# A change to a kernel

A Trainium2 kernel in Tile. Each change is traced through the code before it is run; then its result is given, and at the end why.

## The inputs

From the reference program:

~~~python
D_MODEL = 1024
BATCH = 1
SEQ = 2048
DEPTH = 1
CHUNK = 64
QBLOCK = 128
MIX_WIDTH = D_MODEL
DIFF_HEADS = 4
DIFF_DH = 64
DIFF_VD = 2 * DIFF_DH
FOX_HEADS = 8
FOX_DH = 64
ROPE_THETA = 500000.0
ROPE_DIM = DIFF_DH // 4
D_FF = ((8 * D_MODEL // 3 + 255) // 256) * 256
EPS = 1e-5
NEG = -1e30
DIFF_QK_W = DIFF_HEADS * 2 * DIFF_DH
DIFF_V_W = DIFF_HEADS * DIFF_VD
FOX_W = FOX_HEADS * FOX_DH
PROJ_W = 2 * DIFF_QK_W + DIFF_V_W + 3 * FOX_W + FOX_HEADS
SPLITS = (DIFF_QK_W,
          2 * DIFF_QK_W,
          2 * DIFF_QK_W + DIFF_V_W,
          2 * DIFF_QK_W + DIFF_V_W + FOX_W,
          2 * DIFF_QK_W + DIFF_V_W + 2 * FOX_W,
          2 * DIFF_QK_W + DIFF_V_W + 3 * FOX_W)
kernel_name = "hybrid_diffattn_forgetting_attn_block"
_drawn_inputs = setup_inputs
def setup_inputs(seed: int = 0) -> dict:
    key = jax.random.key(seed)
    ks = jax.random.split(key, 16)
    f32 = jnp.float32
    nrm = lambda k, shp, s: jax.random.normal(k, shp, f32) * s
    return {
        "x": jax.random.normal(ks[0], (BATCH, SEQ, D_MODEL), f32),
        "norm1_g": 1.0 + nrm(ks[1], (DEPTH, D_MODEL), 0.02),
        "w_in": nrm(ks[2], (DEPTH, D_MODEL, PROJ_W), D_MODEL ** -0.5),
        "b_f": 3.0 + nrm(ks[3], (DEPTH, FOX_HEADS), 0.5),
        "lam_q1": nrm(ks[4], (DEPTH, DIFF_DH), 0.1),
        "lam_k1": nrm(ks[5], (DEPTH, DIFF_DH), 0.1),
        "lam_q2": nrm(ks[6], (DEPTH, DIFF_DH), 0.1),
        "lam_k2": nrm(ks[7], (DEPTH, DIFF_DH), 0.1),
        "subln_g": 1.0 + nrm(ks[8], (DEPTH, DIFF_VD), 0.02),
        "w_out": nrm(ks[9], (DEPTH, MIX_WIDTH, D_MODEL), MIX_WIDTH ** -0.5),
        "norm2_g": 1.0 + nrm(ks[10], (DEPTH, D_MODEL), 0.02),
        "w_gate": nrm(ks[11], (DEPTH, D_MODEL, D_FF), D_MODEL ** -0.5),
        "w_up": nrm(ks[12], (DEPTH, D_MODEL, D_FF), D_MODEL ** -0.5),
        "w_down": nrm(ks[13], (DEPTH, D_FF, D_MODEL), D_FF ** -0.5),
        "normf_g": 1.0 + nrm(ks[14], (D_MODEL,), 0.02),
    }
def setup_inputs(seed=0):
    import zlib
    import numpy as np
    out = dict(_drawn_inputs(seed))
    spreads = {}
    factors = {'lam_k1': 3.37, 'lam_q2': 3.594, 'subln_g': 5.005, 'norm2_g': 4.461, 'normf_g': 2.875}
    for name, (base, spread) in spreads.items():
        noise = np.random.default_rng([zlib.crc32(name.encode()), seed]).standard_normal(out[name].shape)
        drawn = base * np.exp(spread * noise) if base else spread * noise
        out[name] = __import__('jax').numpy.asarray(drawn.astype(out[name].dtype))
    for name, factor in factors.items():
        out[name] = (out[name] * factor).astype(out[name].dtype)
    return out
~~~

## The kernel

This version passes the check below. Parts that the changes do not touch are left out, as marked.

~~~python
import math
from contextlib import ExitStack
from functools import partial
import numpy as np
import concourse.bass as bass
import concourse.tile as tile
from concourse import mybir
from concourse.masks import make_identity
from concourse._compat import with_exitstack
F32 = mybir.dt.float32
F32R = mybir.dt.float32r
BF16 = mybir.dt.bfloat16
AF = mybir.ActivationFunctionType
ALU = mybir.AluOpType
PSUM = bass.MemoryType.PSUM
P = 128
S = 2048
D = 1024
DK = D // P
NT = S // P
NCH = S // 512
DH = 64
VD = 128
NDIFF = 4
NFOX = 8
ROPE = 16
THETA = 500000.0
FF = 2816
NF = FF // P
PW = 3080
EPS = 1e-5
NEG = -1e30
# ... lines 33 to 39 stand in the diff
FIN_F = 3
FIN2_D = 3
SQ = 9
# ... lines 43 to 50 stand in the diff
LOOK_D = 3.25
OVER_F = 1.0
OVER_D = 0.5
LAM_INIT = 0.8 - 0.6 * math.exp(0.0)
O_DQ, O_DK, O_DV, O_FQ, O_FK, O_FV = 0, 512, 1024, 1536, 2048, 2560
@with_exitstack
def block_kernel(
    ctx: ExitStack,
    tc: tile.TileContext,
    x: bass.AP,
    norm1_g: bass.AP,
    w_e: bass.AP,
    w_t: bass.AP,
    b_f: bass.AP,
    lam_q1: bass.AP,
    lam_k1: bass.AP,
    lam_q2: bass.AP,
    lam_k2: bass.AP,
    subln_g: bass.AP,
    w_out: bass.AP,
    norm2_g: bass.AP,
    w_gate: bass.AP,
    w_up: bass.AP,
    w_down: bass.AP,
    normf_g: bass.AP,
    rope: bass.AP,
    out: bass.AP,
# ... lines 78 to 84 stand in the diff
    dram = ctx.enter_context(tc.tile_pool(name="dram", bufs=1, space=bass.MemoryType.DRAM))
    def f32(ap):
        return ap.bitcast(F32)
    ident = const.tile([P, P], F32, name="ident")
    make_identity(nc, ident)
    identb = const.tile([P, P], BF16, name="identb")
    nc.vector.tensor_copy(identb, ident)
    causal = const.tile([P, P], BF16, name="causal")
    nc.vector.memset(causal, 0.0)
    nc.gpsimd.affine_select(
        out=causal, in_=causal, pattern=[[-1, P]], base=0, channel_multiplier=1,
        compare_op=ALU.is_ge, fill=NEG,
    )
    chunked = const.tile([P, 64], BF16, name="chunked")
    nc.vector.memset(chunked, 0.0)
    nc.vector.memset(chunked[0:64, :], NEG)
    mhalf = const.tile([P, 8], F32, name="mhalf")
    nc.vector.memset(mhalf, -0.5)
    gcol = const.tile([P, 2, DK], F32, name="gcol")
    sublnb = const.tile([P, VD], F32, name="sublnb")
    neglam = const.tile([P, 1], F32, name="neglam")
    fq_d = [dram.tile([8, 2, DH, 2, 256], F32, name=f"fq_d{g}") for g in range(4)]
    fk_d = [dram.tile([2, P, S], F32, name=f"fk_d{g}") for g in range(4)]
    dq_d = dram.tile([8, 8, DH, 2, 256], F32, name="dq_d")
    dk_d = dram.tile([2, 8 * DH, S], F32, name="dk_d")
    dv_d = dram.tile([S, NDIFF, VD], F32, name="dv_d")
# ... lines 111 to 116 stand in the diff
    def split_psum(hi, lo, ps):
        nc.scalar.copy(hi, ps)
        nc.vector.tensor_sub(lo, ps, f32(hi))
    with ExitStack() as c1:
        raw = c1.enter_context(tc.tile_pool(name="rawA", bufs=3))
        hpool = c1.enter_context(tc.tile_pool(name="hT", bufs=1))
        wp = c1.enter_context(tc.tile_pool(name="wA", bufs=14))
        cA = c1.enter_context(tc.tile_pool(name="cA", bufs=1))
        psT = c1.enter_context(tc.tile_pool(name="psTA", bufs=2, space=PSUM))
        psM = c1.enter_context(tc.tile_pool(name="psMA", bufs=6, space=PSUM))
        def slot(shape, dt, name):
            return wp.tile(shape, dt, name=name, tag="w4k")
        hTh, hTl = [], []
        for c in range(NCH):
            hTh.append(hpool.tile([P, DK, 512], F32R, name=f"hTh{c}"))
            hTl.append(hpool.tile([P, DK, 512], F32R, name=f"hTl{c}"))
        def load_x(t):
            xt = slot([P, D], F32, "xt")
            nc.sync.dma_start(out=xt, in_=x[t * P:(t + 1) * P, :])
            return xt
        def norm(xt, on_act):
            ss = small.tile([P, 1], F32, name="ss")
            r = small.tile([P, 1], F32, name="rstd")
            if on_act:
                s2 = small.tile([P, 2], F32, name="s2")
                for h in range(2):
                    pj = psM.tile([P, 512], F32, name="psM")
                    nc.scalar.activation(pj, xt[:, h * 512:(h + 1) * 512], AF.Square, accum_out=s2[:, h:h + 1])
                nc.vector.tensor_add(ss, s2[:, 0:1], s2[:, 1:2])
                rstd_of(r, ss, 1)
                nc.scalar.activation(xt, xt, AF.Copy, scale=r)
            else:
                sq = slot([P, D], F32, "sq")
                nc.vector.tensor_tensor_reduce(sq, xt, xt, 1.0, 0.0, ALU.mult, ALU.add, ss)
                rstd_of(r, ss, 1)
                nc.vector.tensor_scalar(xt, xt, r, None, ALU.mult)
        def norm_two(rows):
            rs = []
            for xt in rows:
                ss = small.tile([P, 1], F32, name="ss")
                r = small.tile([P, 1], F32, name="rstd")
                s2 = small.tile([P, 2], F32, name="s2")
                pj = psM.tile([P, 512], F32, name="psM")
                nc.scalar.activation(pj, xt[:, 0:512], AF.Square, accum_out=s2[:, 0:1])
                sq = slot([P, 512], F32, "sqh")
                b = xt[:, 512:1024]
                nc.vector.tensor_tensor_reduce(sq, b, b, 1.0, 0.0, ALU.mult, ALU.add, s2[:, 1:2])
                nc.gpsimd.tensor_tensor(ss, s2[:, 0:1], s2[:, 1:2], ALU.add)
                rstd_of(r, ss, 1)
                rs.append(r)
            for xt, r in zip(rows, rs):
                nc.scalar.activation(xt[:, 0:512], xt[:, 0:512], AF.Copy, scale=r)
                nc.vector.tensor_scalar(xt[:, 512:1024], xt[:, 512:1024], r, None, ALU.mult)
        def turn(c, rows, k):
            ps = psT.tile([P, 512], F32, name="psT")
            for t4 in range(4):
                nc.tensor.transpose(ps[:, t4 * P:(t4 + 1) * P], rows[t4][:, k * P:(k + 1) * P], ident)
            nc.scalar.activation(hTh[c][:, k, :], ps, AF.Copy, scale=gcol[:, 0, k:k + 1])
            nc.vector.scalar_tensor_tensor(
                hTl[c][:, k, :], ps, gcol[:, 0, k:k + 1], f32(hTh[c][:, k, :]), ALU.mult, ALU.subtract)
        def turn_two(c, h, rows):
            hs = slice(h * 256, (h + 1) * 256)
            for k0 in range(0, DK, 2):
                ps = psT.tile([P, 512], F32, name="psT")
                for ki in range(2):
                    for i in range(2):
                        nc.tensor.transpose(ps[:, (2 * ki + i) * P:(2 * ki + i + 1) * P],
                                            rows[i][:, (k0 + ki) * P:(k0 + ki + 1) * P], ident)
                for ki in range(2):
                    k = k0 + ki
                    pv = ps[:, ki * 256:(ki + 1) * 256]
                    nc.scalar.activation(hTh[c][:, k, hs], pv, AF.Copy, scale=gcol[:, 0, k:k + 1])
                    nc.vector.scalar_tensor_tensor(
                        hTl[c][:, k, hs], pv, gcol[:, 0, k:k + 1], f32(hTh[c][:, k, hs]), ALU.mult, ALU.subtract)
        def raw_e(e):
            r = raw.tile([P, DK, P], F32, name="wraw", tag="wraw")
            nc.sync.dma_start(out=r, in_=w_e[e])
            return r
        def split_e(r):
            hi = slot([P, DK, P], F32R, "whi")
            lo = slot([P, DK, P], F32R, "wlo")
            nc.scalar.copy(hi, r)
            nc.vector.tensor_sub(lo, r, f32(hi))
            return hi, lo
        def load_e(e):
            return split_e(raw_e(e))
        def load_t(off, n):
            ws = []
            for k in range(DK):
                r = raw.tile([P, 520], F32, name="wraw2", tag="wraw")
                nc.sync.dma_start(out=r[:, 0:n], in_=w_t[k * P:(k + 1) * P, off:off + n])
                w = slot([P, 2, 520], F32R, "wt")
                nc.scalar.copy(w[:, 0, 0:n], r[:, 0:n])
                nc.vector.tensor_sub(w[:, 1, 0:n], r[:, 0:n], f32(w[:, 0, 0:n]))
                ws.append(w)
            return ws
        def mm3(ps, k, lh, ll, rh, rl):
            nc.tensor.matmul(ps, lh, rh, start=k == 0, stop=False)
            nc.tensor.matmul(ps, lh, rl, start=False, stop=False)
            nc.tensor.matmul(ps, ll, rh, start=False, stop=k == DK - 1)
        def e_major(w, c, ps=None, cs=slice(0, 512)):
            if ps is None:
                ps = psM.tile([P, 512], F32, name="psM")
            for k in range(DK):
                mm3(ps[:, cs], k, w[0][:, k, :], w[1][:, k, :], hTh[c][:, k, cs], hTl[c][:, k, cs])
            return ps
        def t_major(ws, t, lo, n):
            c, o = t // 4, (t % 4) * P
            ps = psM.tile([P, 512], F32, name="psM")
            for k in range(DK):
                mm3(ps[:, 0:n], k, hTh[c][:, k, o:o + P], hTl[c][:, k, o:o + P],
                    ws[k][:, 0, lo:lo + n], ws[k][:, 1, lo:lo + n])
# ... lines 229 to 244 left out
        rows = [load_x(0), load_x(1)]
# ... lines 246 to 248 left out
        ps = psM.tile([P, 512], F32, name="psM")
# ... lines 250 to 263 left out
        for c in range(NCH):
            nxt = [load_x(4 * c + 4 + i) for i in range(4)] if c + 1 < NCH else None
            for e in range(4):
# ... lines 267 to 275 left out
                hl = slot([P, 2, 512], F32R, "hl")
# ... lines 277 to 290 left out
        nxt = w4_
        for e in range(4):
            w = nxt
            if e < 3:
                nxt = load_e(5 + e)
            else:
                wt = load_t(0, 520)
            for c in range(NCH):
                ps = e_major(w, c)
                hl = slot([P, 2, 512], F32R, "hl")
# ... lines 301 to 316 left out
        nc.scalar.activation(es, es, AF.Exp, scale=-1.0)
# ... lines 318 to 320 left out
        def forget_sums():
# ... lines 322 to 324 left out
            for c in range(NCH):
                ps = psT.tile([P, 512], F32, name="psT")
                for t4 in range(4):
                    nc.tensor.transpose(ps[0:NFOX, t4 * P:(t4 + 1) * P], zs[:, c * 4 + t4, :], ident)
                cs = slot([NFOX, 512], F32, "cs")
# ... lines 330 to 342 left out
        nxt = load_e(10)
        for c in range(NCH):
# ... lines 345 to 360 left out
            for i in range(2):
                hl = slot([P, 2, 512], F32R, "hl")
# ... lines 363 to 365 left out
        for e in range(6):
            w = nxt
            if e < 5:
                nxt = load_e(11 + e)
            else:
                wt = load_t(520, 512)
            for c in range(NCH):
                ps = e_major(w, c)
                hl = slot([P, 2, 512], F32R, "hl")
                split_psum(hl[:, 0, :], hl[:, 1, :], ps)
                put = put_queries if e < 3 else put_comps
# ... lines 377 to 382 left out
    with ExitStack() as c2:
        def pool(name, bufs):
            return c2.enter_context(tc.tile_pool(name=name, bufs=bufs, reuse_waits="tile"))
        kp, qp, cp, sq, vp = pool("kp", 3), pool("qp", 3), pool("cp", 6), pool("sq", SQ), pool("vp", 3)
        sp, pt, ob, zp = pool("sp", SP), pool("pt", PT), pool("ob", 2), pool("zp", 1)
        psS = c2.enter_context(tc.tile_pool(name="psS", bufs=4, space=PSUM, reuse_waits="tile"))
        psP = c2.enter_context(tc.tile_pool(name="psP", bufs=3, space=PSUM, reuse_waits="tile"))
        psO = c2.enter_context(tc.tile_pool(name="psO", bufs=1, space=PSUM, reuse_waits="tile"))
# ... lines 391 to 401 left out
        def load_group(g, b, later=None):
            cols = slice(b * 1024, (b + 1) * 1024)
            ks = kp.tile([P, 2, 1024], F32R, name="ks")
            kh, kl = (dk_d[i][g * P:(g + 1) * P, cols] if g < NDIFF else fk_d[g - NDIFF][i][:, cols] for i in range(2))
# ... lines 406 to 410 left out
            rows = slice(b * 8, (b + 1) * 8)
# ... lines 412 to 426 left out
        def values_of(g, rows):
            if g >= NDIFF:
                h = (g - NDIFF) * 2
                v = vp.tile([P, 8, 256], F32R, name="v", tag="v")
                src = fv_d[:, h:h + 2].rearrange("(t p) h c d -> p t (h c d)", p=P)[:, rows]
# ... lines 432 to 436 left out
        def begin(g, j, n):
# ... lines 438 to 440 left out
            src = (dq_d[2 * g:2 * g + 2, j] if g < NDIFF else fq_d[g - NDIFF][j]).rearrange("m r h t -> r m (h t)")
# ... lines 442 to 446 left out
        def scores(u, s):
# ... lines 448 to 454 left out
            st = [None, None]
            for m in range(2):
                u.p[s, m] = [(lo, hi, (sq if m or u.n < FIRST else sp).tile([P, 1024], F32, name="p_sb")) for lo, hi in halves]
            for a, cw in chunks:
                pss = [psS.tile([P, 512], F32, name="psS") for _ in range(2)]
                mw = max(cw, 256)
                ks, _, cks = u.kv[a // 1024]
                cols = slice(a % 1024, a % 1024 + mw)
                last = a + cw == w
# ... lines 464 to 471 left out
                for m in range(2):
                    lo, hi, pt_ = [e for e in u.p[s, m] if e[0] <= a < e[1]][0]
                    ov = pt_[:, a - lo:a - lo + cw]
                    if fox:
                        mx = small.tile([P, 1], F32, name="mx", bufs=8)
# ... lines 477 to 480 left out
                    else:
                        mx = small.tile([P, 1], F32, name="mx", bufs=8)
# ... lines 483 to 490 left out
            def expo(m, i):
                lo, hi, pt_ = u.p[s, m][i]
                pv = pt_[:, 0:hi - lo]
                acc = u.l[:, 1 - s, m:m + 1] if nh == 1 else lp[:, i, m:m + 1]
# ... lines 495 to 509 left out
        def p_of(u, s, m, kt):
            a = kt * P
            lo, hi, t = [e for e in u.p[s, m] if e[0] <= a < e[1]][0]
# ... lines 513 to 525 left out
        def values(u):
# ... lines 527 to 531 left out
            def pv(m, kt, i, th):
                st, sp_ = count[0] == 0, count[0] == total - 1
# ... lines 534 to 555 left out
            def end(osb):
                mo = ob.tile([P, 2, VD], F32, name="mo")
                po = psP.tile([P, 2, 2, P], F32, name="po", tag="psP")
# ... lines 559 to 569 left out
                else:
                    for s in range(2):
                        nc.tensor.transpose(po[:, 1 - s, 0, :], osb[:, 0, s * P:(s + 1) * P], ident)
                    ss = small.tile([P, 2], F32, name="oss")
                    le = small.tile([P, 2], F32, name="ole")
                    for s in range(2):
                        nc.scalar.activation(mo[:, s, :], po[:, s, 0, :], AF.Square, accum_out=ss[:, s:s + 1])
                    nc.gpsimd.tensor_tensor(le, u.l[:, :, 0], u.l[:, :, 0], ALU.mult)
                    nc.gpsimd.tensor_scalar(le, le, EPS, 0.0, ALU.mult, ALU.add)
                    nc.gpsimd.tensor_scalar(ss, ss, 1.0 / VD, 0.0, ALU.mult, ALU.add)
                    nc.gpsimd.tensor_tensor(ss, ss, le, ALU.add)
                    nc.gpsimd.tensor_tensor(ss, ss, mhalf[:, 0:2], ALU.pow)
                    late.append((clock[0] + FIN2_D, u.n, 1, partial(scaled, mo, po, ss)))
                    return
                store(mo)
            def scaled(mo, po, ss):
                for s in range(2):
                    nc.scalar.activation(mo[:, s, :], po[:, s, 0, :], AF.Copy, scale=ss[:, s:s + 1])
                nc.gpsimd.tensor_tensor(mo, mo, sublnb.unsqueeze(1).broadcast_to([P, 2, VD]), ALU.mult)
                store(mo)
            def store(mo):
                c0 = u.g * VD if u.g < NDIFF else NDIFF * VD + (u.g - NDIFF) * VD
                rows = mix_d[2 * u.j * P:(2 * u.j + 2) * P, c0:c0 + VD].rearrange("(b p) c -> p b c", p=P)
                nc.gpsimd.dma_start(out=rows, in_=mo)
            step = 0
            for k0 in range(0, nk, 2):
                for m in range(nm):
                    ps = psP.tile([P, 512], F32, name="ps", tag="psP")
                    lastg = k0 == nk - 2
                    for i in range(2):
                        for s in range(2):
                            if lastg and i == 1 and s == 1:
                                continue
                            nc.tensor.transpose(
                                ps[:, (2 * i + s) * P:(2 * i + s + 1) * P],
                                p_of(u, s, m, k0 + i), ident)
# ... lines 606 to 612 left out
                    if fox:
                        hi = th[:, 0].rearrange("p a b -> p (a b)")[:, 0:n]
                        lo = th[:, 1].rearrange("p a b -> p (a b)")[:, 0:n]
                    step += 1
                    clock[0] += 1
                    if fox and not lastg and step % POOL_EVERY == 1:
                        pf = ob.tile([P, 512], F32, name="pf")
                        nc.scalar.copy(pf, ps)
                        nc.gpsimd.tensor_scalar(hi, pf, 1.0, 0.0, ALU.mult, ALU.add)
                        nc.gpsimd.tensor_sub(lo, pf, f32(hi))
                        lag = POOL_LAG
                    elif fox:
                        split_psum(hi, lo, ps[:, 0:n])
                        lag = PV_LAG
                    else:
                        nc.scalar.copy(th.rearrange("p a b -> p (a b)")[:, 0:n], ps[:, 0:n])
                        lag = PV_LAG_D
                    late.append((clock[0] + lag, u.n, 0, partial(pair, m, k0, th)))
                    run_late(clock[0])
                    yield
        order = [4, 5, 6, 7, 0, 1, 2, 3]
        units = [(g, j) for g in order for j in range(8)]
        waiting = []
        loaded = {order[0]: [load_group(order[0], 0, waiting)]}
        made = [begin(*units[n], n) for n in range(3)]
        loaded[order[0]].append(load_group(order[0], 1, waiting))
# ... lines 639 to 643 left out
        def score_stream():
            for i in range(2 * len(units)):
                g, j = units[i // 2]
                if i % 2 == 0:
                    while len(made) < min(i // 2 + 2, len(units)):
                        g_, j_ = units[len(made)]
                        made.append(begin(g_, j_, len(made)))
                    if i // 2 % 8 == LOAD_AT and order.index(g) + 1 < len(order):
                        nxt = order[order.index(g) + 1]
                        loaded[nxt] = [load_group(nxt, 0)]
                    if i // 2 % 8 == HALF_AT and g != order[0]:
                        loaded[g].append(load_group(g, 1))
# ... lines 656 to 661 left out
                for k, _ in enumerate(steps):
# ... lines 663 to 666 left out
                    yield i + (k + 1) / n
            while todo:
                todo.pop(0)()
            yield 2.0 * len(units) + 4
        stream = score_stream()
        at = [0.0]
        def advance(to):
            while at[0] < min(to, 2.0 * len(units) + 4):
                at[0] = next(stream)
        for i, (g, j) in enumerate(units):
            base = 2 * i + (LOOK_F if g >= NDIFF else LOOK_D)
            advance(base)
            n = (j + 1) * (2 if g >= NDIFF else 1)
            for k, _ in enumerate(values(made[i])):
                advance(base + 2.0 * (k + 1) / n)
            made[i] = None
        while late:
            run_late(1 << 20)
# ... lines 685 to 886 stand in the diff
    w = np.asarray(w_in)[0]
    qk = w[:, O_DQ:O_DV].reshape(D, 16, DH)
    cols = [w[:, O_FQ:O_FK], w[:, O_FK:O_FV], qk[:, :, 0:8].reshape(D, P), qk[:, :, 8:16].reshape(D, P)]
    for m in (0, 8):
        for d in (16, 32, 48):
            cols.append(qk[:, m:m + 8, d:d + 16].reshape(D, P))
# ... lines 893 to 898 stand in the diff
    return np.stack([np.cos(ang), np.sin(ang)]).astype(np.float32)
def kernel(**inputs):
    import concourse.bacc as _bacc
    from concourse.bass_utils import run_bass_kernel_spmd as _run
    nc = _bacc.Bacc("TRN2", target_bir_lowering=False, num_devices=1)
# ... lines 904 to 909 stand in the diff
        args.append(nc.dram_tensor(f"in_{name}_dram", a.shape, mybir.dt.from_np(a.dtype), kind="ExternalInput").ap())
    args.append(nc.dram_tensor("out_0_dram", (1, S, D), F32, kind="ExternalOutput").ap())
    with tile.TileContext(nc) as tc:
        block_kernel(tc, *args)
    r = _run(nc, [arrays], core_ids=[0])
    return r.results[0]["out_0_dram"]
~~~

## The check

Each version is built for the chip and then run in the instruction-level simulator with its race detector on. The run must end, and the outputs must be finite and agree with the reference within bounds. A version can fail by a data race, a semaphore race, a deadlock, NaN or inf, wrong values, a read of memory that it has not written, or a refusal by the build. The simulator fills memory that was never written with NaN and refuses most reads of bytes that still belong to an earlier tile. Tile gives a tile its slot at its first write; tiles of one tag take their slots in the order in which the code first writes them, while other ready work may be reordered; a deadlock over slots is found when the kernel is built. The race detector takes semaphore waits and drains, with what follows from them, as order. Queue order serves between TensorE's matmuls and transposes, except in the row-tile case below; on another engine it does not order a compute instruction's write after an earlier compute instruction's read, whatever the distance. It also counts as data races, when nothing orders them, two engines on one PSUM bank and 32-partition quadrant, reads included; two matmuls from different row tiles of one tiling mode into one bank and quadrant; and two Pool instructions in which different Q7 cores both read or both write the same 16 partitions, the cores being counted from each operand's start partition. A wait on an engine's compute instruction covers its earlier compute instructions. Most reads of SBUF or PSUM bytes last written under another tensor's name are refused, padding included.

## Change 1, to the kernel above

~~~diff
--- before.py
+++ after.py
@@ -33,7 +33,6 @@
 POOL_EVERY = 5
 POOL_LAG = 5
 HALF_AT = 2
-HALVES = (0, 1)
 LOAD_AT = 4
 PV_LAG = 3
 PV_LAG_D = 2
@@ -43,8 +42,6 @@
 FIRST = 2
 SP = 9
 PT = 5
-MIX_AHEAD = 2
-GU_AT = 0
 TURNS = ((), (), (0, 1, 2, 3), (4, 5, 6, 7))
 FIN_D = 1
 LOOK_F = 3.25
@@ -78,7 +75,7 @@
 ):
     nc = tc.nc
     x, w_out = x[0], w_out[0]
-    w_gate, w_up, w_down = w_gate[0], w_up[0], w_down[0]
+    w_down = w_down[0]
     out = out[0]
     const = ctx.enter_context(tc.tile_pool(name="const", bufs=1))
     small = ctx.enter_context(tc.tile_pool(name="small", bufs=4))
@@ -111,6 +108,10 @@
     fv_d = dram.tile([S, NFOX, 2, DH], F32, name="fv_d")
     ck_d = dram.tile([NFOX, S], F32, name="ck_d")
     mix_d = dram.tile([S, D], F32, name="mix_d")
+    x1_d = dram.tile([S, D], F32, name="x1_d")
+    h2_d = dram.tile([NCH, 2, 2, P, 4, 256], F32, name="h2_d")
+    a_d = dram.tile([2, 7, NF // 4 + 1, P, 2, 512], F32, name="a_d")
+    wd_d = dram.tile([7, NF // 4 + 1, P, 2, 512], F32, name="wd_d")
     def rstd_of(dst, ss, n, eps=EPS, mean=1.0 / D):
         nc.gpsimd.tensor_scalar(dst, ss, mean, eps, ALU.mult, ALU.add)
         nc.gpsimd.tensor_tensor(dst, dst, mhalf[:, 0:n], ALU.pow)
@@ -685,202 +686,339 @@
     with ExitStack() as c3:
         def pool(name, bufs):
             return c3.enter_context(tc.tile_pool(name=name, bufs=bufs, reuse_waits="tile"))
-        rawC, hp0, w4, hp1 = pool("rawC", 4), pool("hp0", 1), pool("w4", 20), pool("hp1", 1)
-        x1p, afp = pool("x1p", 9), pool("afp", 2)
-        psT = c3.enter_context(tc.tile_pool(name="psTC", bufs=2, space=PSUM, reuse_waits="tile"))
-        psM = c3.enter_context(tc.tile_pool(name="psMC", bufs=6, space=PSUM, reuse_waits="tile"))
-        def slot(shape, dt, name):
-            return w4.tile(shape, dt, name=name, tag="w4")
-        def load_w(src, shape):
-            r = rawC.tile(shape, F32, name="rawc", tag="rawc")
-            nc.sync.dma_start(out=r, in_=src)
-            hi = slot(shape, F32R, "whi")
-            lo = slot(shape, F32R, "wlo")
-            nc.scalar.copy(hi, r)
-            nc.vector.tensor_sub(lo, r, f32(hi))
-            return hi, lo
-        def prep_wo(n):
-            return [load_w(w_out[k * P:(k + 2) * P, n * 512:(n + 1) * 512].rearrange("(k p) c -> p k c", p=P),
-                           [P, 2, 512]) for k in range(0, DK, 2)]
-        def new_mix():
-            return [(p.tile([P, DK, 512], F32R, name="mh", tag="h2h"),
-                     p.tile([P, DK, 512], F32R, name="ml", tag="h2l")) for p in (hp0, hp1)]
-        def prep_mix(half, t8, mT):
-            mh, ml = mT[t8 // 4]
-            t = half * 8 + t8
-            mx = rawC.tile([P, DK, P], F32, name="mx", tag="rawc")
+        mp, xp, rawO, wop, hp = pool("mT", 3), pool("xO", 3), pool("rawO", 4), pool("wO", 1), pool("hO", 4)
+        psT = c3.enter_context(tc.tile_pool(name="psTO", bufs=3, space=PSUM, reuse_waits="tile"))
+        psM = c3.enter_context(tc.tile_pool(name="psMO", bufs=5, space=PSUM, reuse_waits="tile"))
+        mixT, wo = {}, {}
+        def prep_mix(t):
+            if t % 4 == 0:
+                mixT[t // 4] = (mp.tile([P, DK, 512], F32R, name="mh", tag="mh"),
+                                mp.tile([P, DK, 512], F32R, name="ml", tag="ml"))
+            mh, ml = mixT[t // 4]
+            mx = rawO.tile([P, DK, P], F32, name="mx", tag="rawO")
             nc.sync.dma_start(out=mx.rearrange("p k c -> p (k c)"), in_=mix_d[t * P:(t + 1) * P, :])
-            tt = slice(t8 % 4 * P, (t8 % 4 + 1) * P)
+            tt = slice(t % 4 * P, (t % 4 + 1) * P)
             for q in range(2):
                 qs = slice(q * 4, q * 4 + 4)
                 ps = psT.tile([P, 512], F32, name="psT")
                 for k in range(4):
                     nc.tensor.transpose(ps[:, k * P:(k + 1) * P], mx[:, q * 4 + k, :], ident)
                 split_psum(mh[:, qs, tt], ml[:, qs, tt], ps.rearrange("p (a b) -> p a b", b=P))
-        def load_gu(fg):
-            fs = slice(fg * P, (fg + 2) * P)
-            wg, wu = [], []
-            for kk in range(2):
-                rows_ = slice(kk * 512, (kk + 1) * 512)
-                wg.append(load_w(w_gate[rows_, fs].rearrange("(k p) f -> p k f", p=P), [P, 4, 256]))
-                wu.append(load_w(w_up[rows_, fs].rearrange("(k p) f -> p k f", p=P), [P, 4, 256]))
-            return wg, wu
-        mT = new_mix()
-        for t8 in range(MIX_AHEAD):
-            prep_mix(HALVES[0], t8, mT)
-        wo = prep_wo(0)
-        for half in HALVES:
-            x1 = []
-            h2h, h2l = [], []
-            def out_proj(t8, n):
-                mh, ml = mT[t8 // 4]
-                tt = slice(t8 % 4 * P, (t8 % 4 + 1) * P)
-                if n == 0:
-                    xt = x1p.tile([P, D], F32, name="x1")
-                    x1.append(xt)
-                    t = half * 8 + t8
-                    nc.sync.dma_start(out=xt, in_=x[t * P:(t + 1) * P, :])
-                ps = psM.tile([P, 512], F32, name="psM")
-                for k in range(DK):
-                    wh, wl = wo[k // 2][0][:, k % 2, :], wo[k // 2][1][:, k % 2, :]
-                    nc.tensor.matmul(ps, mh[:, k, tt], wh, start=k == 0, stop=False)
-                    nc.tensor.matmul(ps, mh[:, k, tt], wl, start=False, stop=False)
-                    nc.tensor.matmul(ps, ml[:, k, tt], wh, start=False, stop=k == DK - 1)
-                xs = x1[t8][:, n * 512:(n + 1) * 512]
-                nc.vector.tensor_add(xs, ps, xs)
-            def turn_h2(t2):
-                hh, hl = h2h[t2 // 2], h2l[t2 // 2]
-                cols = slice(t2 % 2 * 256, (t2 % 2 + 1) * 256)
-                rows = []
-                for i in range(2):
-                    xt = x1[t2 * 2 + i]
-                    hn = slot([P, D], F32, "hn")
-                    ss = small.tile([P, 1], F32, name="ss")
-                    nc.scalar.activation(hn, xt, AF.Square, accum_out=ss)
-                    r = small.tile([P, 1], F32, name="rstd")
-                    rstd_of(r, ss, 1)
-                    nc.scalar.activation(hn, xt, AF.Copy, scale=r)
-                    rows.append(hn)
-                for k0 in range(0, DK, 2):
+        def prep_wo(n, k):
+            r = rawO.tile([P, 2, 512], F32, name="wor", tag="rawO")
+            nc.sync.dma_start(out=r, in_=w_out[k * P:(k + 2) * P, n * 512:(n + 1) * 512].rearrange(
+                "(k p) c -> p k c", p=P))
+            hi = wop.tile([P, 2, 512], F32R, name=f"woh{n}{k}")
+            lo = wop.tile([P, 2, 512], F32R, name=f"wol{n}{k}")
+            nc.scalar.copy(hi, r)
+            nc.vector.tensor_sub(lo, r, f32(hi))
+            wo[n, k] = (hi, lo)
+        rows = {}
+        def out_proj(t, n):
+            mh, ml = mixT[t // 4]
+            tt = slice(t % 4 * P, (t % 4 + 1) * P)
+            if n == 0:
+                rows[t] = xp.tile([P, D], F32, name="x1")
+                nc.sync.dma_start(out=rows[t], in_=x[t * P:(t + 1) * P, :])
+            ps = psM.tile([P, 512], F32, name="psM")
+            for k in range(DK):
+                wh, wl = (w[:, k % 2, :] for w in wo[n, k // 2 * 2])
+                nc.tensor.matmul(ps, mh[:, k, tt], wh, start=k == 0, stop=False)
+                nc.tensor.matmul(ps, mh[:, k, tt], wl, start=False, stop=False)
+                nc.tensor.matmul(ps, ml[:, k, tt], wh, start=False, stop=k == DK - 1)
+            xs = rows[t][:, n * 512:(n + 1) * 512]
+            nc.vector.tensor_add(xs, ps, xs)
+        def second_norm(t):
+            xt = rows[t]
+            nc.gpsimd.dma_start(out=x1_d[t * P:(t + 1) * P, :], in_=xt)
+            hn = hp.tile([P, D], F32, name="hn", tag="hO")
+            ss = small.tile([P, 1], F32, name="ss")
+            nc.scalar.activation(hn, xt, AF.Square, accum_out=ss)
+            r = small.tile([P, 1], F32, name="rstd")
+            rstd_of(r, ss, 1)
+            nc.scalar.activation(hn, xt, AF.Copy, scale=r)
+            rows[t] = hn
+        def turn_h2(t2):
+            for kh in range(2):
+                b = hp.tile([P, 4, 256], F32, name="h2b", tag="hO")
+                for k0 in range(0, 4, 2):
                     ps = psT.tile([P, 512], F32, name="psT")
                     for ki in range(2):
                         for i in range(2):
+                            k = kh * 4 + k0 + ki
                             nc.tensor.transpose(ps[:, (2 * ki + i) * P:(2 * ki + i + 1) * P],
-                                                rows[i][:, (k0 + ki) * P:(k0 + ki + 1) * P], ident)
+                                                rows[2 * t2 + i][:, k * P:(k + 1) * P], ident)
                     for ki in range(2):
-                        k = k0 + ki
+                        k = kh * 4 + k0 + ki
                         pv = ps[:, ki * 256:(ki + 1) * 256]
-                        oh = hh[:, k, cols]
-                        nc.scalar.activation(oh, pv, AF.Copy, scale=gcol[:, 1, k:k + 1])
-                        nc.vector.scalar_tensor_tensor(hl[:, k, cols], pv, gcol[:, 1, k:k + 1], f32(oh),
-                                                       ALU.mult, ALU.subtract)
-            for t8 in range(8):
-                out_proj(t8, 0)
-                if t8 + MIX_AHEAD < 8:
-                    prep_mix(half, t8 + MIX_AHEAD, mT)
-                if t8 == 4:
-                    wo1 = prep_wo(1)
-            wo = wo1
-            for t8 in range(8):
-                out_proj(t8, 1)
-                if t8 == GU_AT:
-                    nxt = load_gu(0)
-                if t8 % 4 == 3:
-                    p = hp0 if t8 == 3 else hp1
-                    h2h.append(p.tile([P, DK, 512], F32R, name="h2h", tag="h2h"))
-                    h2l.append(p.tile([P, DK, 512], F32R, name="h2l", tag="h2l"))
-                    turn_h2(t8 // 2 - 1)
-                if t8 % 4 == 3:
-                    turn_h2(t8 // 2)
-            def keep(ins):
-                return tc.keep_in_program_order(ins) if final else ins
-            def square_sum(t8, n0, n1, ss):
-                xs = x1[t8][:, n0:n1]
-                sq = slot([P, D], F32, "fsq")
-                sn = small.tile([P, 1], F32, name="ss")
-                keep(nc.vector.tensor_tensor_reduce(sq[:, n0:n1], xs, xs, 1.0, 0.0 if ss is None else ss,
-                                                    ALU.mult, ALU.add, sn))
-                return sn
-            def finish(t8, o, r):
-                t = half * 8 + t8
-                keep(nc.vector.scalar_tensor_tensor(o, x1[t8], r, normfb, ALU.mult, ALU.mult))
-                nc.sync.dma_start(out=out[t * P:(t + 1) * P, :], in_=o)
-            def finish_last(t8, r):
-                t = half * 8 + t8
-                o = slot([P, D], F32, "fo")
-                xt = x1[t8]
-                nc.gpsimd.tensor_mul(xt[:, 0:512], xt[:, 0:512], normfb[:, 0:512])
-                nc.scalar.activation(o[:, 0:512], xt[:, 0:512], AF.Copy, scale=r)
-                nc.scalar.dma_start(out=out[t * P:(t + 1) * P, 0:512], in_=o[:, 0:512])
-                keep(nc.vector.scalar_tensor_tensor(o[:, 512:1024], xt[:, 512:1024], r, normfb[:, 512:1024],
-                                                    ALU.mult, ALU.mult))
-                nc.sync.dma_start(out=out[t * P:(t + 1) * P, 512:1024], in_=o[:, 512:1024])
-            pend = []
-            if half == HALVES[0]:
-                normfb = x1p.tile([P, D], F32, name="normfb", bufs=1)
-                nc.sync.dma_start(out=normfb, in_=normf_g.partition_broadcast(P))
-            for fg in range(0, NF, 2):
-                wg, wu = nxt
-                wd = [load_w(w_down[(fg + fi) * P:(fg + fi + 1) * P, :], [P, D]) for fi in range(2)]
-                a = {}
-                for fi in range(2):
-                    cs = slice(fi * P, (fi + 1) * P)
-                    for c in range(2):
-                        pss = []
-                        for w in (wg, wu):
-                            ps = psM.tile([P, 512], F32, name="psM")
-                            for k in range(DK):
-                                wh, wl = w[k // 4][0][:, k % 4, cs], w[k // 4][1][:, k % 4, cs]
-                                nc.tensor.matmul(ps, wh, h2h[c][:, k, :], start=k == 0, stop=False)
-                                nc.tensor.matmul(ps, wh, h2l[c][:, k, :], start=False, stop=False)
-                                nc.tensor.matmul(ps, wl, h2h[c][:, k, :], start=False, stop=k == DK - 1)
-                            pss.append(ps)
-                        af = afp.tile([P, 512], F32, name="af")
-                        nc.scalar.activation(af, pss[0], AF.Silu)
-                        nc.vector.tensor_mul(af, af, pss[1])
-                        aa = slot([P, 2, 512], F32R, "aa")
-                        nc.scalar.copy(aa[:, 0, :], af)
-                        nc.vector.tensor_sub(aa[:, 1, :], af, f32(aa[:, 0, :]))
-                        a[fi, c] = aa
-                if fg + 2 < NF:
-                    nxt = load_gu(fg + 2)
-                elif half == HALVES[0]:
-                    mT = new_mix()
-                    for t8 in range(MIX_AHEAD):
-                        prep_mix(HALVES[1], t8, mT)
-                    wo = prep_wo(0)
-                final = half == HALVES[1] and fg == NF - 2
-                for t in range(8):
-                    c, ts_ = t // 4, slice((t % 4) * P, (t % 4 + 1) * P)
-                    last = final and t == 7
-                    ss = None
-                    for n0, n1 in ((0, 512), (512, 768), (768, 1024)) if last else ((0, 512), (512, 1024)):
-                        ns = slice(n0, n1)
-                        ps = psM.tile([P, 512], F32, name="psM")
-                        pv = ps[:, 0:n1 - n0]
-                        for fi in range(2):
-                            ah, al = a[fi, c][:, 0, ts_], a[fi, c][:, 1, ts_]
-                            nc.tensor.matmul(pv, ah, wd[fi][0][:, ns], start=fi == 0, stop=False)
-                            nc.tensor.matmul(pv, ah, wd[fi][1][:, ns], start=False, stop=False)
-                            nc.tensor.matmul(pv, al, wd[fi][0][:, ns], start=False, stop=fi == 1)
-                        keep(nc.vector.tensor_add(x1[t][:, ns], pv, x1[t][:, ns]))
-                        if last:
-                            ss = square_sum(t, n0, n1, ss)
-                    if fg == NF - 2:
-                        if not last:
-                            fo = slot([P, D], F32, "fo")
-                            ss = small.tile([P, 1], F32, name="ss")
-                            nc.scalar.activation(fo, x1[t], AF.Square, accum_out=ss)
-                        r = small.tile([P, 1], F32, name="rstd")
-                        rstd_of(r, ss, 1)
-                        if pend:
-                            finish(*pend.pop())
-                        if last:
-                            finish_last(t, r)
+                        if ki:
+                            nc.vector.tensor_scalar(b[:, k0 + ki, :], pv, gcol[:, 1, k:k + 1], None, ALU.mult)
                         else:
-                            pend.append((t, fo, r))
-                if pend:
-                    finish(*pend.pop())
+                            nc.scalar.activation(b[:, k0 + ki, :], pv, AF.Copy, scale=gcol[:, 1, k:k + 1])
+                nc.gpsimd.dma_start(out=h2_d[t2 // 2, kh, t2 % 2], in_=b)
+        prep_mix(0)
+        for k in range(0, DK, 2):
+            prep_wo(0, k)
+        prep_mix(1)
+        for t in range(NT):
+            out_proj(t, 0)
+            if t == 0:
+                for k in range(0, DK, 2):
+                    prep_wo(1, k)
+            if t + 2 < NT:
+                prep_mix(t + 2)
+            out_proj(t, 1)
+            second_norm(t)
+            if t % 2 and t > 1:
+                turn_h2(t // 2 - 1)
+        turn_h2(NT // 2 - 1)
+    with ExitStack() as c4:
+        def pool(name, bufs):
+            return c4.enter_context(tc.tile_pool(name=name, bufs=bufs, reuse_waits="tile"))
+        hop, rawp, opp, t2p, np_ = pool("hop", 1), pool("rawF", 6), pool("opF", 7), pool("t2", 18), pool("nf", 1)
+        psF = c4.enter_context(tc.tile_pool(name="psF", bufs=8, space=PSUM, reuse_waits="tile"))
+        ORDER = ("P1", "P2", "P6", "P5", "P7", "P3", "P4")
+        T_OF = dict(P1="B11", P2="B21", P3="B22", P4="T4", P5="T1", P6="T2", P7="T3")
+        PLACE = {p: n for n, p in enumerate(("P7", "P4", "P1", "P2", "P6", "P5", "P3"))}
+        def raw(shape, name):
+            return rawp.tile(shape, F32, name=name, tag="raw")
+        def t2(name):
+            return t2p.tile([P, 512], F32, name=name, tag="t2")
+        def bank():
+            return psF.tile([P, 512], F32, name="psF", tag="psF")
+        def split(hi, lo, src):
+            nc.scalar.copy(hi, src)
+            nc.vector.tensor_sub(lo, src, f32(hi))
+        ops_h = {}
+        def new_h2():
+            for p in sorted(PLACE, key=PLACE.get):
+                ops_h[p] = (hop.tile([P, 4, 512], F32R, name=f"hh{p}"), hop.tile([P, 4, 512], F32R, name=f"hl{p}"))
+        def prep_h2(half):
+            for q in range(2):
+                cs = slice(q * 256, (q + 1) * 256)
+                def put(p, src):
+                    hi, lo = ops_h[p]
+                    split(hi[:, :, cs], lo[:, :, cs], src)
+                b = {}
+                for kh, c in ((0, 0), (1, 0), (0, 1), (1, 1)):
+                    b[kh, c] = raw([P, 4, 256], "h2r")
+                    nc.sync.dma_start(out=b[kh, c], in_=h2_d[half * 2 + c, kh, q])
+                b11, b21, b12, b22 = b[0, 0], b[1, 0], b[0, 1], b[1, 1]
+                put("P1", b11)
+                yield
+                put("P2", b21)
+                nc.gpsimd.tensor_tensor(b11, b12, b11, ALU.subtract)
+                yield
+                nc.gpsimd.tensor_tensor(b12, b22, b12, ALU.subtract)
+                put("P5", b11)
+                yield
+                nc.vector.tensor_sub(b11, b22, b11)
+                put("P6", b11)
+                yield
+                put("P7", b12)
+                nc.gpsimd.tensor_tensor(b21, b21, b11, ALU.subtract)
+                yield
+                put("P3", b22)
+                yield
+                put("P4", b21)
+                yield
+        def load_gate_up(n):
+            out = []
+            for w in (w_gate, w_up):
+                r = [raw([P, 2, 512], "wr") for _ in range(2)]
+                for f in range(2):
+                    nc.sync.dma_start(out=r[f], in_=w[n, :, f])
+                out.append(r)
+            return out
+        def sums(a11, a12, a21, a22, eng):
+            s = {p: t2(f"s{p}") for p in ("P5", "P6", "P7", "P3")}
+            eng(s["P5"], a21, a22, ALU.add)
+            eng(s["P6"], s["P5"], a11, ALU.subtract)
+            eng(s["P7"], a11, a21, ALU.subtract)
+            eng(s["P3"], a12, s["P6"], ALU.subtract)
+            return dict(s, P1=a11, P2=a12, P4=a22)
+        def strassen_in(r, dst):
+            s = sums(r[0][:, 0], r[0][:, 1], r[1][:, 0], r[1][:, 1], nc.gpsimd.tensor_tensor)
+            A, B, C = None, None, None
+            for p in ORDER:
+                o = opp.tile([P, 2, 512], F32R, name="wop", tag="op")
+                split(o[:, 0, :], o[:, 1, :], s[p])
+                hh, hl = ops_h[p]
+                if p == "P1":
+                    A = bank()
+                elif p == "P2":
+                    C = bank()
+                elif p == "P5":
+                    B = bank()
+                acc = dict(P2=C, P5=B, P3=B).get(p, A)
+                first = p in ("P1", "P2", "P5")
+                for k in range(4):
+                    ks_ = slice(k * P, (k + 1) * P)
+                    st, sp_ = first and k == 0, k == 3
+                    nc.tensor.matmul(acc, o[:, 0, ks_], hh[:, k, :], start=st, stop=False, skip_group_check=not first)
+                    nc.tensor.matmul(acc, o[:, 0, ks_], hl[:, k, :], start=False, stop=False,
+                                     skip_group_check=not first)
+                    nc.tensor.matmul(acc, o[:, 1, ks_], hh[:, k, :], start=False, stop=sp_,
+                                     skip_group_check=not first)
+                if p == "P1":
+                    u1 = t2("u1")
+                    nc.scalar.copy(u1, A)
+                elif p == "P2":
+                    nc.vector.tensor_add(dst[0], C, u1)
+                elif p == "P6":
+                    u2 = t2("u2")
+                    nc.scalar.copy(u2, A)
+                elif p == "P7":
+                    u3 = t2("u3")
+                    nc.scalar.copy(u3, A)
+                    nc.vector.tensor_add(dst[2], B, u3)
+                elif p == "P3":
+                    nc.vector.tensor_add(dst[1], B, u2)
+            return A
+        def gate_up(half, n, w):
+            g = [t2("g") for _ in range(4)]
+            gl = strassen_in(w[0], g)
+            for i in range(4):
+                nc.scalar.activation(g[i], g[i] if i < 3 else gl, AF.Silu)
+            u = [t2("u") for _ in range(3)]
+            ul = strassen_in(w[1], u)
+            for i in range(3):
+                (nc.vector if i else nc.gpsimd).tensor_mul(g[i], g[i], u[i])
+            nc.vector.tensor_mul(g[3], g[3], ul)
+            b11, b12, b22, b21 = g
+            po = nc.gpsimd.dma_start
+            pt_ = nc.gpsimd.tensor_tensor
+            def put(p, src):
+                po(out=a_d[half, PLACE[p], n // 2, :, n % 2, :], in_=src)
+            t1, t2_, t3, t4 = t2("t"), t2("t"), t2("t"), t2("t")
+            pt_(t1, b12, b11, ALU.subtract)
+            put("P1", b11)
+            put("P5", t1)
+            pt_(t2_, b22, t1, ALU.subtract)
+            pt_(t3, b22, b12, ALU.subtract)
+            put("P6", t2_)
+            put("P3", b22)
+            put("P7", t3)
+            nc.vector.tensor_sub(t4, b21, t2_)
+            put("P2", b21)
+            put("P4", t4)
+        def down_sums(n):
+            r = []
+            for f in (n, n + NF // 2):
+                r.append(raw([P, 2, 512], "wd"))
+                nc.sync.dma_start(out=r[-1].rearrange("p a b -> p (a b)"), in_=w_down[f * P:(f + 1) * P, :])
+            s = sums(r[0][:, 0], r[1][:, 0], r[0][:, 1], r[1][:, 1], nc.vector.tensor_tensor)
+            for p in ("P5", "P6", "P7", "P3"):
+                nc.sync.dma_start(out=wd_d[PLACE[p], n // 2, :, n % 2, :], in_=s[p])
+        def down(half, between):
+            xs = {}
+            for t in range(8):
+                for i in range(2):
+                    xs[t, i] = t2("x1")
+                    nc.sync.dma_start(out=xs[t, i], in_=x1_d[(half * 8 + t) * P:(half * 8 + t + 1) * P,
+                                                            i * 512:(i + 1) * 512])
+            sqs = {}
+            def add(acc, i, j):
+                for b in range(4):
+                    xt = xs[4 * j + b, i]
+                    nc.vector.tensor_add(xt, acc[b], xt)
+            def square(t, i):
+                sq = t2("sq")
+                ss = small.tile([P, 1], F32, name="ssf", bufs=20)
+                nc.scalar.activation(sq, xs[t, i], AF.Square, accum_out=ss)
+                sqs[t, i] = ss
+            def finish(t):
+                ss = small.tile([P, 1], F32, name="ss")
+                r = small.tile([P, 1], F32, name="rstd")
+                nc.gpsimd.tensor_tensor(ss, sqs[t, 0], sqs[t, 1], ALU.add)
+                rstd_of(r, ss, 1)
+                for i in range(2):
+                    nc.vector.scalar_tensor_tensor(xs[t, i], xs[t, i], r, normfb[:, i * 512:(i + 1) * 512],
+                                                   ALU.mult, ALU.mult)
+                    rows_ = slice((half * 8 + t) * P, (half * 8 + t + 1) * P)
+                    nc.sync.dma_start(out=out[rows_, i * 512:(i + 1) * 512], in_=xs[t, i])
+            A, B, C = None, None, None
+            for p in ORDER:
+                if p == "P1":
+                    A = [bank() for _ in range(4)]
+                elif p == "P2":
+                    C = [bank() for _ in range(4)]
+                elif p == "P5":
+                    B = [bank() for _ in range(4)]
+                acc = dict(P2=C, P5=B, P3=B).get(p, A)
+                first = p in ("P1", "P2", "P5")
+                for n0 in range(0, NF // 2, 2):
+                    nn = min(2, NF // 2 - n0)
+                    ra, rw = raw([P, 2, 512], "ar"), raw([P, 2, 512], "wr")
+                    nc.sync.dma_start(out=ra[:, 0:nn], in_=a_d[half, PLACE[p], n0 // 2, :, 0:nn, :])
+                    if p in ("P1", "P2", "P4"):
+                        f0, i = dict(P1=(0, 0), P2=(NF // 2, 0), P4=(NF // 2, 1))[p]
+                        src = w_down[(f0 + n0) * P:(f0 + n0 + nn) * P, i * 512:(i + 1) * 512]
+                        nc.sync.dma_start(out=rw[:, 0:nn], in_=src.rearrange("(a p) c -> p a c", p=P))
+                    else:
+                        nc.sync.dma_start(out=rw[:, 0:nn], in_=wd_d[PLACE[p], n0 // 2, :, 0:nn, :])
+                    ah, al, wh, wl = (opp.tile([P, 2, 512], F32R, name=x_, tag="op") for x_ in ("ah", "al", "wh", "wl"))
+                    split(ah[:, 0:nn], al[:, 0:nn], ra[:, 0:nn])
+                    split(wh[:, 0:nn], wl[:, 0:nn], rw[:, 0:nn])
+                    for n in range(nn):
+                        for b in range(4):
+                            bs = slice(b * P, (b + 1) * P)
+                            st, sp_ = first and n0 + n == 0, n0 + n == NF // 2 - 1
+                            nc.tensor.matmul(acc[b], ah[:, n, bs], wh[:, n, :], start=st, stop=False,
+                                             skip_group_check=not first)
+                            nc.tensor.matmul(acc[b], ah[:, n, bs], wl[:, n, :], start=False, stop=False,
+                                             skip_group_check=not first)
+                            nc.tensor.matmul(acc[b], al[:, n, bs], wh[:, n, :], start=False, stop=sp_,
+                                             skip_group_check=not first)
+                    if between:
+                        next(between, None)
+                if p == "P1":
+                    add(A, 0, 0)
+                elif p == "P2":
+                    add(C, 0, 0)
+                elif p == "P6":
+                    add(A, 0, 1)
+                    for b in range(4):
+                        square(b, 0)
+                elif p == "P5":
+                    add(B, 1, 1)
+                elif p == "P7":
+                    add(A, 1, 1)
+                    for b in range(4):
+                        square(4 + b, 1)
+                elif p == "P3":
+                    add(B, 0, 1)
+                    for b in range(4):
+                        square(4 + b, 0)
+                        finish(4 + b)
+                elif p == "P4":
+                    add(A, 1, 0)
+                    for b in range(4):
+                        square(b, 1)
+                        finish(b)
+        normfb = np_.tile([P, D], F32, name="normfb")
+        nc.sync.dma_start(out=normfb, in_=normf_g.partition_broadcast(P))
+        new_h2()
+        for _ in prep_h2(0):
+            pass
+        nxt = load_gate_up(0)
+        for half in range(2):
+            for n in range(NF // 2):
+                w = nxt
+                gate_up(half, n, w)
+                if n + 1 < NF // 2:
+                    nxt = load_gate_up(n + 1)
+                if half == 0:
+                    down_sums(n)
+            between = None
+            if half == 0:
+                new_h2()
+                between = prep_h2(1)
+            down(half, between)
+            if half == 0:
+                for _ in between:
+                    pass
+                nxt = load_gate_up(0)
 _INS = ['x', 'norm1_g', 'w_e', 'w_t', 'b_f', 'lam_q1', 'lam_k1', 'lam_q2', 'lam_k2', 'subln_g', 'w_out',
         'norm2_g', 'w_gate', 'w_up', 'w_down', 'normf_g', 'rope']
 def lay_out(w_in):
@@ -893,6 +1031,9 @@
     e = np.concatenate(cols, axis=1).reshape(DK, P, 16, P).transpose(2, 1, 0, 3)
     t = np.concatenate([w[:, O_FV:PW], w[:, O_DV:O_FQ]], axis=1)
     return np.ascontiguousarray(e), np.ascontiguousarray(t)
+def lay_out_ffn(w):
+    w = np.asarray(w)[0].reshape(2, 4, P, 2, NF // 2, P)
+    return np.ascontiguousarray(w.transpose(4, 2, 3, 0, 1, 5)).reshape(NF // 2, P, 2, 2, 512)
 def rope_tables():
     inv = (THETA ** (-np.arange(0, ROPE, 2, dtype=np.float64) / ROPE)).astype(np.float32)
     ang = (np.arange(S, dtype=np.float32)[None, :] * inv[:, None]).astype(np.float64)
@@ -904,6 +1045,7 @@
     arrays, args = {}, []
     given = dict(inputs, rope=rope_tables())
     given["w_e"], given["w_t"] = lay_out(inputs["w_in"])
+    given["w_gate"], given["w_up"] = lay_out_ffn(inputs["w_gate"]), lay_out_ffn(inputs["w_up"])
     for name in _INS:
         a = np.ascontiguousarray(given[name])
         arrays[f"in_{name}_dram"] = a
~~~

### Trace

1. Hunks in the diff's order.
 - `HALVES`, `MIX_AHEAD` and `GU_AT` are removed; `w_gate` and `w_up` are no longer indexed by `[0]`.
 - DRAM tiles `x1_d`, `h2_d`, `a_d` and `wd_d` are added.
 - Block c3 becomes the output projection. SBUF pools: `mT` 3, `xO` 3, `rawO` 4, `wO` 1, `hO` 4. PSUM: `psTO` 3 and `psMO` 5. Tag `hO` holds both `hn` and `h2b`.
 - Block c4 is a Winograd feed-forward. SBUF: `hop` 1, `rawF` 6, `opF` 7, `t2` 18, `nf` 1. PSUM: `psF` 8.
 - Host side: `lay_out_ffn` reshapes `w_gate` and `w_up` to (11, 128, 2, 2, 512).

2. Removed names. The old c3 body was the printed user of all three constants, and it goes with them. `w_gate[n, :, f]` on the new array gives [128, 2, 512], the shape of `raw([P, 2, 512], "wr")`. This closes.

3. Host layout. `reshape(2, 4, P, 2, NF // 2, P)` splits D into (kh, k, p) and FF into (fh, n, f). The transpose `(4, 2, 3, 0, 1, 5)` gives n, p, fh, kh, (k f). So `r[0][:, 0]` is A11 (f half 0, k half 0), `r[0][:, 1]` is A12, `r[1][:, 0]` is A21 and `r[1][:, 1]` is A22, as `sums` expects. `o[:, 0, ks_]` is then a [128, 128] stationary operand. Correct.

4. Winograd algebra.
 - `sums` gives S1 = A21+A22, S2 = S1-A11, S3 = A11-A21 and S4 = A12-S2.
 - `prep_h2` gives T1 = B12-B11, T2 = B22-T1, T3 = B22-B12 and B21-T2.
 - A holds M1, then +M6, +M7, +M4'. B holds M5, then +M3.
 - dst[0] = M1+M2, dst[2] = M5+(M1+M6+M7), dst[1] = M5+M3+(M1+M6), and the returned A is C21.
 
 All four blocks match. In `down`, `add(A, 0, 1)` after P6, `add(B, 1, 1)` after P5, `add(A, 1, 1)` after P7, `add(B, 0, 1)` after P3 and `add(A, 1, 0)` after P4 give the same sums. Each `square` follows the last add to its block.

5. Accumulation with start=False into A after a read. Only P1 starts A, at k == 0. The Trainium skill's page on PSUM says that a matmul without `first_mm` adds where the bit is set and that a ScalarE or VectorE access leaves the bits alone. P2 and P5 start in other banks, so A's bits remain set. Closed.

6. DRAM contents. `a_d[..., n // 2, :, n % 2, :]` is written for n = 0..10, so pair 5 has only index 0. The read at n0 = 10 has nn = 1 and takes `0:nn`. `wd_d` behaves alike, for P5, P6, P7 and P3 only, while P1, P2 and P4 read `w_down`. `h2_d[t2 // 2, kh, t2 % 2]` covers 4 x 2 x 2 blocks, all that `prep_h2` reads. No unwritten byte is read.

7. Slots in c4, provided c4 is reached. `down` keeps 16 `x1` tiles in `t2` and leaves two for `sq`, which die after one instruction. `raw` holds four `h2r` and two of `ra`/`rw`, six in all. `psF` holds A 4 and C 4, and B follows C's release. These fit if any freed slot can be taken.

8. `turn_h2` reads one bank from two engines: ScalarE at ki = 0 and VectorE at ki = 1. Is this unordered? Tile serialises a same-bank pair of two engines within a tensor, so the two reads do not overlap.

9. Slots of tag `hO`. `second_norm(t)` allocates `hn = hp.tile([P, D], F32, name="hn", tag="hO")`, first written by the Square activation, and leaves it in `rows[t]`. The condition is `if t % 2 and t > 1: turn_h2(t // 2 - 1)`.
 - t = 0: hn0 takes slot 1.
 - t = 1: hn1 takes slot 2; 1 > 1 is false, so no turn.
 - t = 2: hn2 takes slot 3.
 - t = 3: hn3 takes slot 4, then `turn_h2(0)` is called.
 
 Inside it, `b = hp.tile([P, 4, 256], F32, name="h2b", tag="hO")` is the fifth tile of a tag with four slots. Which earlier tile can be released before b's first write?

10. Readers of the four tiles. hn2 and hn3 are read by `turn_h2(1)`, called at t = 5, so they stay. hn0 and hn1 are read by the transposes `rows[2 * t2 + i][:, k * P:(k + 1) * P]` with k = kh * 4 + k0 + ki:
 - ps1: kh 0, k0 0, k = 0, 1.
 - ps2: kh 0, k0 2, k = 2, 3.
 - ps3: kh 1, k0 0, k = 4, 5.
 - ps4: kh 1, k0 2, k = 6, 7.
 
 So hn0 and hn1 are released only after the transposes into ps4.

11. Can PE run ahead to ps4 before b exists? The transposes do not touch b, so only PSUM slots matter. `psT` is `bufs=3`, and `ps` is of that one tag. ps1, ps2 and ps3 fill three slots, and ps4 must have one of them back. ps1 and ps2 are released by copies into the kh = 0 `b`; ps3 by copies into the kh = 1 `b`. Both tiles come from `hO`.

12. The cycle: the first write of b(kh 0) waits for hn0 or hn1; those wait for the transposes into ps4; ps4 waits for ps1, ps2 or ps3; ps1 waits for its copy into b(kh 0). Could b be first written before hn3 and take its slot? Tiles of one tag are first written in code order, and `second_norm(t)` stands before `turn_h2`, so hn2 and hn3 come first. Could `prep_mix` free a bank? Its `ps` tiles share the same three slots and are earlier in order, so at best all three are empty when ps1 arrives, as assumed. No reordering opens the cycle.

13. Forecast. The algebra, layouts and DRAM coverage hold. The allocation at t = 3 does not: four `hn` tiles fill `hO`, and four PSUM tiles are needed from three slots before any `hn` can go. The cycle holds on every schedule and should be found when the kernel is built, before any value is computed. An SBUF shortage in c4 is the lesser risk: 112 + 24 + 28 + 36 + 4 = 204 KiB, the same as the old c3's 16 + 64 + 80 + 40 + 4, so only the `ssf` tiles are growth.

Verdict before the run: it deadlocks (chance of passing: 4 in 100).

### Result

The version deadlocked.

~~~text
DeadlockException: Deadlock detected!
Tile mx_16103 (needed by I-16104, InstDMACopy from kernel.py::699) is waiting for a slot of tag 'rawO' of pool 'rawO' (bufs=4); all of that tag's slots are held by mx_15725, mx_15803, mx_15915, mx_15993.
Tile psT_15689 (needed by I-15690, InstMatmult from kernel.py::749) is waiting for a slot of tag 'psT' (without tag= or offset=, a tile's tag is its name) of pool 'psTO' (bufs=3); all of that tag's slots are held by psT_15666, psT_15673, psT_15682.
Tile h2b_15665 (needed by I-15671, InstActivation from kernel.py::757) is waiting for a slot of tag 'hO' of pool 'hO' (bufs=4); all of that tag's slots are held by hn_15422, hn_15500, hn_15580, hn_15658.
Tile x1_15965 (needed by I-15966, InstDMACopy from kernel.py::722) is waiting for a slot of tag 'x1' (without tag= or offset=, a tile's tag is its name) of pool 'xO' (bufs=3); all of that tag's slots are held by x1_15697, x1_15775, x1_15885.
If the tiles on a line above must be live at the same time, raise bufs= for their tag or give some of them another tag.
  line 1054, in kernel: with tile.TileContext(nc) as tc:
~~~

## Trying a fix

Steps 9 to 12 found this: h2b_15665 needs a slot of `hO` held by hn_15422 to hn_15658, and psT_15689 is the fourth bank wanted from `psTO`'s three. The repair must leave `b` a slot before the fourth `hn`; turning at even t does so without enlarging SBUF.

~~~diff
--- before.py
+++ after.py
@@ -770,5 +770,5 @@
             out_proj(t, 1)
             second_norm(t)
-            if t % 2 and t > 1:
+            if t % 2 == 0 and t > 1:
                 turn_h2(t // 2 - 1)
         turn_h2(NT // 2 - 1)
~~~

At t = 2, hn0 to hn2 leave the fourth slot for the kh = 0 `b`; after its DMA the kh = 1 `b` can take that slot, and hn3 follows once the transposes free hn0 or hn1. t = 2 to 14 still turns pairs 0 to 6, and the last call turns pair 7. No pool grows. The risk is a fault that the deadlock hid in c4: its slots or its accumulation into bank A. Chance of passing: 84 in 100.

The patched version passed the check.

The run confirms that the call at even t lets the build finish and that c4 hid no second fault that the check sees; the patched version was not run on a chip. The patch cures the fault for the check and keeps every part of the change. At t = 2 the kh = 1 `b` need not wait for the DMA of the kh = 0 `b`. The copies into the kh = 0 `b` give ps1's bank back, so the transposes into ps4 can finish and free hn0 and hn1 as well. Nor must a repair leave `b` a slot before the fourth `hn`: by the same count, a fourth bank in `psTO`, taken from `psMO`, would let the transposes into ps4 run before `b` is written. That variant was not run.

## Why change 1 failed

The rule is in the check's text: a slot is taken at first write, in code order within a tag. So a tile whose writes drain PSUM banks needs a slot before the last reads of its sources, if those reads want more banks than the pool has.

Before the change `hn` took a slot of tag `w4`, of 20, while the copies out of `psT` went into `h2h` and `h2l` tiles of `hp0` and `hp1`. The old `psT` pool had only two banks, but the copies that emptied them needed no slot that `hn` held.

The `mx` and `x1` lines of the message are likely work queued behind the same stop.

On a chip. The build stops while the instructions are being ordered, so no program exists and nothing reaches a chip.

The trace in hindsight. The forecast of a deadlock at build was right, and for the real cause. Steps 9 to 12 decided it and hold against the message. Recounted, c4 comes to 112 + 24 + 28 + 36 + 4 = 204 KiB and the old c3 to 16 + 64 + 80 + 40 + 4 = 204 KiB. The patched version keeps the host layout, the products, the accumulation, the DRAM reads and the c4 pools, so its pass settles steps 3 to 8 and the space doubt of step 13 as far as the check goes.

To carry over. When a change lets producer and consumer tiles share one tag, count the producers live at the consumer's first write, and count whether the PSUM slots let the producers' last reads finish before that write.
